# A change to a kernel

A Trainium2 kernel in raw Bass. Each change is traced through the code before it is run; then its result is given, and at the end why.

## The inputs

From the reference program:

~~~python
D_MODEL = 1024
BATCH = 1
SEQ = 1024
DEPTH = 1
ATT_HEADS = 8
ATT_HEAD_DIM = 64
ATT_WIDTH = ATT_HEADS * ATT_HEAD_DIM
Q_BLOCK = 128
FORGET_BIAS_CENTER = 2.0
GM_GROUPS = 4
GM_GROUP_DIM = 128
GM_WIDTH = GM_GROUPS * GM_GROUP_DIM
GM_CHUNK = 128
PEER_HEADS = 8
PEER_KEY_DIM = 256
PEER_HALF = PEER_KEY_DIM // 2
N_KEYS = 128
N_EXPERTS = N_KEYS * N_KEYS
PEER_TOPK = 16
PEER_TOK_BLOCK = 128
IN_COLS = 3 * ATT_WIDTH + ATT_HEADS + 2 * GM_WIDTH + 2 * D_MODEL
SPLIT_POINTS = (ATT_WIDTH, 2 * ATT_WIDTH, 3 * ATT_WIDTH, 3 * ATT_WIDTH + ATT_HEADS,
                3 * ATT_WIDTH + ATT_HEADS + 2 * GM_WIDTH,
                3 * ATT_WIDTH + ATT_HEADS + 2 * GM_WIDTH + D_MODEL)
EPS = 1e-6
kernel_name = "fox_gmlp_peer_adaln_hybrid"
_drawn_inputs = setup_inputs
def setup_inputs(seed: int = 0) -> dict:
    key = jax.random.key(seed)
    ks = jax.random.split(key, 20)
    nrm = jax.random.normal
    L, D = DEPTH, D_MODEL
    return {
        "x": nrm(ks[0], (BATCH, SEQ, D), jnp.float32),
        "c": nrm(ks[1], (BATCH, D), jnp.float32),
        "w_mod": nrm(ks[2], (L, D, 6 * D), jnp.float32) * (0.5 * D ** -0.5),
        "b_mod": nrm(ks[3], (L, 6 * D), jnp.float32) * 0.02,
        "norm1_g": 1.0 + 0.05 * nrm(ks[4], (L, D), jnp.float32),
        "w_in": nrm(ks[5], (L, D, IN_COLS), jnp.float32) * D ** -0.5,
        "b_forget": FORGET_BIAS_CENTER + 0.5 * nrm(ks[6], (L, ATT_HEADS), jnp.float32),
        "ln_v_g": 1.0 + 0.05 * nrm(ks[7], (L, GM_WIDTH), jnp.float32),
        "w_spatial": nrm(ks[8], (L, GM_GROUPS, GM_CHUNK, GM_CHUNK), jnp.float32) * GM_CHUNK ** -0.5,
        "b_spatial": 1.0 + 0.1 * nrm(ks[9], (L, GM_GROUPS, GM_CHUNK), jnp.float32),
        "w_branch_a": nrm(ks[10], (L, ATT_WIDTH, D), jnp.float32) * ATT_WIDTH ** -0.5,
        "w_branch_b": nrm(ks[11], (L, GM_WIDTH, D), jnp.float32) * GM_WIDTH ** -0.5,
        "w_out": nrm(ks[12], (L, D, D), jnp.float32) * D ** -0.5,
        "norm2_g": 1.0 + 0.05 * nrm(ks[13], (L, D), jnp.float32),
        "w_query": nrm(ks[14], (L, D, PEER_HEADS * PEER_KEY_DIM), jnp.float32) * D ** -0.5,
        "sub_keys": nrm(ks[15], (L, PEER_HEADS, 2, N_KEYS, PEER_HALF), jnp.float32) * PEER_HALF ** -0.5,
        "expert_u": nrm(ks[16], (L, N_EXPERTS, D), jnp.float32) * D ** -0.5,
        "expert_v": nrm(ks[17], (L, N_EXPERTS, D), jnp.float32) * PEER_HEADS ** -0.5,
        "final_g": 1.0 + 0.05 * nrm(ks[18], (D,), jnp.float32),
    }
def setup_inputs(seed=0):
    import zlib
    import numpy as np
    out = dict(_drawn_inputs(seed))
    spreads = {}
    factors = {'b_mod': 3.358,
     'norm1_g': 4.522,
     'b_forget': 2.716,
     'ln_v_g': 8.0,
     'b_spatial': 4.318,
     'norm2_g': 14.066}
    for name, (base, spread) in spreads.items():
        noise = np.random.default_rng([zlib.crc32(name.encode()), seed]).standard_normal(out[name].shape)
        drawn = base * np.exp(spread * noise) if base else spread * noise
        out[name] = __import__('jax').numpy.asarray(drawn.astype(out[name].dtype))
    for name, factor in factors.items():
        out[name] = (out[name] * factor).astype(out[name].dtype)
    return out
~~~

## The kernel

This version passes the check below. Parts that the changes do not touch are left out, as marked.

~~~python
from contextlib import ExitStack
import concourse.bass as bass
from concourse import mybir
F32 = mybir.dt.float32
F32R = mybir.dt.float32r
BF16 = mybir.dt.bfloat16
F16 = mybir.dt.float16
U32 = mybir.dt.uint32
ALU = mybir.AluOpType
ACT = mybir.ActivationFunctionType
AX = mybir.AxisListType
P = 128
D = 1024
SEQ = 1024
KD = D // P
TT = SEQ // P
HALF = 512
NH, DH = 8, 64
# ... lines 19 to 21 left out
PH, TOPK, NKEYS = 8, 16, 128
# ... lines 23 to 25 left out
CW = 256
# ... lines 27 to 30 left out
GATHERED = 3
DENSE = SEQ - GATHERED * P
# ... lines 33 to 37 left out
RETRIEVE = "retrieve"
KEEP = 16512
class Core:
    def __init__(self, nc, ctx):
        self.nc, self.ctx, self.kept = nc, ctx, KEEP
        self.early, self.early_sems = ExitStack(), []
        self.second, self.second_sems = ExitStack(), []
        self.psum = ctx.enter_context(nc.psum_tensor("psum", [P, 8, HALF], F32))
        self.bank = [self.psum[:, n, :] for n in range(8)]
    def sem(self, name, lasting=False):
        stack, sems = {False: (self.early, self.early_sems), RETRIEVE: (self.second, self.second_sems)}.get(lasting, (None, None))
        s = (stack or self.ctx).enter_context(self.nc.semaphore(name))
        if stack:
            sems.append(s)
        return s
    def sems(self, name, n, lasting=False):
        return [self.sem(f"{name}{k}", lasting) for k in range(n)]
# ... lines 55 to 57 left out
    def clear_second(self, pool):
        for s in self.second_sems:
            pool.sem_clear(s)
# ... lines 61 to 74 left out
    def at(self, name, kb, shape, dt=F32):
        return self.nc.alloc_sbuf_tensor_at(name, shape, dt, offset=BASE + int(kb * KB))
    def dram(self, name, shape, dt=F32):
        return self.nc.dram_tensor(name, shape, dt, kind="Internal").ap()
def times(eng, n, start=0):
# ... lines 80 to 85 left out
    def __init__(self, core, name, kb_hi, kb_lo, shape):
        self.hi = core.at(name + "_hi", kb_hi, shape, F32R)
        self.lo = core.at(name + "_lo", kb_lo, shape, F32R)
# ... lines 89 to 91 left out
    def __init__(self, core, tag, raw, hi, lo, cw=CW, free=4, lasting=False):
        self.FREE = free
        self.raw = [core.at(f"{tag}_raw{s}", raw[s], [P, KD, cw]) for s in range(2)]
        self.halves = [Halves(core, f"{tag}_w{s}", hi[s], lo[s], [P, KD, cw]) for s in range(2)]
        self.loaded = core.sems(f"{tag}_loaded", 2, lasting)
        self.hi_done = core.sems(f"{tag}_hi_done", 2, lasting)
        self.lo_done = core.sems(f"{tag}_lo_done", 2, lasting)
        self.products = core.sem(f"{tag}_products", lasting)
        self.evicted = core.sem(f"{tag}_evicted", lasting)
    def load(self, sp, s, i, parts, ahead=False):
        if not ahead:
            sp.wait_ge(self.hi_done[s], i + 1)
            sp.wait_ge(self.lo_done[s], i + 1)
        for k, src in parts:
            n = src.shape[0] // P
            sp.dma_start(self.raw[s][:, k:k + n, :], src.rearrange("(k p) n -> p k n", p=P)).then_inc(self.loaded[s], 16)
# ... lines 108 to 121 left out
    def channels_unit(self, nc, pe, bank, s, nb, x, half, unit, kbs=range(KD), xk=0):
# ... lines 123 to 133 left out
def split(nc, hi, lo, src):
    nc.vector.tensor_copy(hi, src)
    nc.vector.drain()
    return nc.vector.tensor_tensor(lo, src, hi.bitcast(F32), ALU.subtract)
# ... lines 138 to 146 left out
    def __init__(self, core, tag, xs, kb_xn, kb_squares, kb_tmp, kb_sums):
        self.xs, self.xn = xs, core.at(f"{tag}_xn", kb_xn, [P, TT, D])
        self.squares = core.at(f"{tag}_squares", kb_squares, [P, D])
        self.tmp = [core.at(f"{tag}_tmp{k}", kb_tmp + 2 * k, [P, HALF]) for k in range(4)]
        self.ss, self.root, self.rstd = (core.at(f"{tag}_s{k}", kb_sums + k / 8, [P, TT]) for k in range(3))
        self.ss_done, self.ms_done, self.root_done, self.xn_done, self.turned, self.affine, self.halved, self.saved = (
            core.sem(f"{tag}_{n}") for n in ("ss_done", "ms_done", "root_done", "xn_done", "turned", "affine", "halved", "saved"))
# ... lines 154 to 175 left out
        self.nc, self.core, self.t = nc, core, t
        self.x, self.w_a, self.w_b, self.w_out, self.x2_dram = x, w_a, w_b, w_out, x2_dram
        self.y, self.yb_hi, self.yb_lo, self.m, self.h2 = y, yb_hi, yb_lo, m, h2
        self.raw = [core.at(f"mg_raw{s}", 168 + 8 * s, [P, KD, CW]) for s in range(2)]
        self.halves = [Halves(core, f"mg_w{s}", 136 - 8 * s, 152 - 8 * s, [P, KD, CW]) for s in range(2)]
        places = ((136, 152), (128, 144), (0, 8), (16, 24))
        self.out_halves = [Halves(core, f"ro_w{c}", *places[c], [P, KD, CW]) for c in range(self.NC)]
        self.gate = [core.at(f"mg_gate{b}", 184 + 8 * b, [P, 2, SEQ]) for b in range(2)]
# ... lines 184 to 191 left out
        self.products, self.evicted = core.sem("mg_products"), core.sem("mg_evicted")
# ... lines 193 to 197 left out
        self.x2_done, self.squared, self.averaged, self.rooted, self.xn_done, self.turned, self.affine, self.halved = (
            core.sem(f"ro_{n}") for n in ("x2_done", "squared", "averaged", "rooted", "xn_done", "turned", "affine", "halved"))
# ... lines 200 to 372 left out
        def turn(tile):
            pe.wait_ge(self.xn_done, tile + 1)
            if tile >= 2:
                pe.wait_ge(self.affine, tile - 1)
            for k in range(KD):
                last = nc.tensor.transpose(self.core.bank[4 + 2 * (tile % 2) + k // 4][:, (k % 4) * P:(k % 4 + 1) * P],
                                           self.xn[tile % 2][:, k * P:(k + 1) * P], self.t.ident[:])
            last.then_inc(self.turned, 1)
# ... lines 381 to 402 left out
def front(nc, core, t, x, c_in, b_mod, norm1_g, norm2_g, ln_v_g, b_forget, norm, ring, ring_g, w_in, w_mod, w_spatial, b_spatial,
# ... lines 404 to 430 left out
    stored, qk_hi = core.sems("pj_stored", 4, True), core.sem("pj_qk_hi")
    ws_in, bs_in, wm_in = core.sem("gm_ws_in"), core.sem("gm_bs_in"), core.sems("gm_wm_in", 2)
    turned, var_done, root_done, wt_done, vn_done, mixed, read = (
        core.sem(f"gm_{n}") for n in ("turned", "var_done", "root_done", "wt_done", "vn_done", "mixed", "read"))
# ... lines 435 to 440 left out
    first = [sum(slot[3] for slot in slots[:n]) for n in range(len(slots) + 1)]
    at_slot = {kind: [n for n, slot in enumerate(slots) if slot[0] == kind][-1] for kind, _, _, _ in groups}
    GV, F, V, LAST = at_slot["gv"], at_slot["f"], at_slot["v"], len(slots) - 1
    TILES = 4 * D // CW
# ... lines 445 to 461 left out
    def place(u):
        return u // TT, u // TT % 2, TT - 1 - u % TT
# ... lines 464 to 473 left out
    with nc.Block() as block:
# ... lines 475 to 893 left out
        def _(act):
# ... lines 895 to 966 left out
            def exp(u):
# ... lines 968 to 971 left out
                nc.scalar.activation(prob[u % 4][:, 0:n], prob[u % 4][:, 0:n], ACT.Exp, bias=neg[:, u % 4:u % 4 + 1],
                                     scale=DH ** -0.5, accum_out=total[:, u % 4:u % 4 + 1]).then_inc(exped, 1)
# ... lines 974 to 1004 left out
        def _(pool):
# ... lines 1006 to 1008 left out
            nc.gpsimd.iota(t.iota16[:], pattern=[[1, TOPK]], base=0, channel_multiplier=0,
                           allow_small_or_imprecise_dtypes=True)
            pool.wait_ge(idsem, 3)
            nc.gpsimd.affine_select(out=t.ident[:], in_=t.ident[:], compare_op=ALU.not_equal, fill=1.0, base=0,
                                    pattern=[[-1, P]], channel_multiplier=1).then_inc(consts, 1)
            nc.gpsimd.affine_select(out=t.mask[:], in_=t.mask[:], compare_op=ALU.is_ge, fill=NEG, base=0,
                                    pattern=[[-1, P]], channel_multiplier=1).then_inc(consts, 1)
            nc.gpsimd.affine_select(out=t.tri[:], in_=t.tri[:], compare_op=ALU.is_ge, fill=0.0, base=0,
                                    pattern=[[1, P]], channel_multiplier=-1).then_inc(consts, 1)
            for use in range(2 * QK_USES):
# ... lines 1019 to 1021 left out
                pool.dma_start(t.qk_dram[0, rows_at, (j // 2) * HALF:(j // 2 + 1) * HALF], staged_r[use % 2][:].bitcast(F32)).then_inc(stored[use % 2], 16)
                pool.wait_ge(ring.evicted, first[QK + c] + j + 1 + ring.FREE)
                pool.dma_start(t.qk_dram[1, rows_at, (j // 2) * HALF:(j // 2 + 1) * HALF],
                               staged_r[2 + use % 2][:].bitcast(F32)).then_inc(stored[2 + use % 2], 16)
            for r in range(2 * GATE_SLOTS):
                pool.wait_ge(ring_g.evicted, r + 1 + ring_g.FREE)
                pool.dma_start(t.gate_dram[(r // 2) * P:(r // 2 + 1) * P, (r % 2) * HALF:(r % 2 + 1) * HALF],
# ... lines 1029 to 1035 stand in the diff
        self.u_rows = expert_u[0].rearrange("(i j) d -> j i d", j=NKEYS)
        self.dram = core.dram("ahead_dram", [self.BLOCKS, P, 2, HD])
        self.turn_bank, self.hide_bank = core.bank[0:2], core.bank[2:4]
        self.un_in, self.stored = core.sems("ah_un_in", 2, True), core.sems("ah_stored", 2, True)
        self.turned, self.hi_out, self.left, self.lo_out, self.hidden, self.gelued = (
            core.sem(f"ah_{n}", True) for n in ("turned", "hi_out", "left", "lo_out", "hidden", "gelued"))
    def place(self, tag, kb_un, kb_g):
        self.un = [self.core.at(f"ah_un_{tag}{m}", kb_un + 4 * m, [P, D]) for m in range(2)]
        self.g = [self.core.at(f"ah_g_{tag}{m}", kb_g + 1.25 * m, [P, HD]) for m in range(2)]
    def ut(self, hh, m, q):
        return hh[:, 4 * q:4 * q + 4, DENSE + m * P:DENSE + (m + 1) * P]
    def load(self, sp, n, m):
        sp.wait_ge(self.turned, n * 2 + 2)
        sp.dma_start(self.un[m][:], self.u_rows[:, bass.ds(n * 8 + 7, 1), :].rearrange("j a d -> j (a d)")).then_inc(self.un_in[m], 16)
    def store(self, sp, n, half):
        sp.wait_ge(self.gelued, n * 2 + (half + 3))
        sp.dma_start(self.dram[bass.ds(n, 1), :, half, :].rearrange("a e t -> e (a t)"), self.g[half][:]).then_inc(self.stored[half], 16)
    def turn(self, pe, n, m, pair):
# ... lines 1054 to 1061 left out
    def leave(self, pe, n, m):
        for q in range(2):
            pe.wait_ge(self.hi_out, n * 2 + (q + 1))
            self.nc.tensor.matmul(self.turn_bank[q].rearrange("p (k n) -> p k n", k=4), self.t.minus[:], self.ut(self.h.hi, m, q),
                                  start=False, stop=True, skip_group_check=True).then_inc(self.left, 1)
    def hide(self, pe, n, m, half):
        pe.wait_ge(self.lo_out, n * 2 + 4)
        pe.wait_ge(self.gelued, n * 2 + (half + 1))
        at, to = slice(DENSE + m * P, DENSE + (m + 1) * P), slice(half * HD, (half + 1) * HD)
        ops = [(a[:, k, at], b[:, k, to]) for a, b in ((self.h.lo, self.h.hi), (self.h.hi, self.h.lo), (self.h.hi, self.h.hi)) for k in range(KD)]
# ... lines 1072 to 1083 stand in the diff
                                      ACT.Copy).then_inc(self.lo_out, 1)
    def gelu(self, act, n, half, first=False):
        act.wait_ge(self.hidden, n * 2 + (half + 5))
        if not first:
            act.wait_ge(self.stored[half], n * 16)
        self.nc.scalar.activation(self.g[half][:], self.hide_bank[half][:, 0:HD], ACT.Gelu_apprx_tanh).then_inc(self.gelued, 1)
# ... lines 1090 to 1095 left out
def retrieve(nc, core, t, ring, sk, sk_in, w_query, h, pick_i, pick_j, gate, ahead, h_rows):
    sk_t = core.at("rt_sk_t", 80, [P, 2 * PH, NKEYS])
    q = [core.at(f"rt_q{s}", 128 + 8 * s, [P, 2, SEQ]) for s in range(2)]
    sc = [core.at(f"rt_sc{s}", 144 + 8 * s, [P, TT, 2, NKEYS]) for s in range(2)]
    rest = core.at("rt_rest", 160, [P, TT, 2, NKEYS])
    NSUM = TOPK + 7 * 8 + 8
# ... lines 1102 to 1105 left out
    best, place = core.at("rt_best", 199, [P, TT, TOPK]), core.at("rt_place", 199.5, [P, TT, TOPK], U32)
# ... lines 1107 to 1111 left out
    placed, apart, hot_done, picked = (core.sem(f"rt_{n}", lasting=RETRIEVE) for n in ("placed", "apart", "hot_done", "picked"))
# ... lines 1113 to 1116 left out
    JOBS = ahead.TAIL
    with nc.Block() as block:
        @block.sync
        def _(sp):
# ... lines 1121 to 1134 left out
        def _(pool):
# ... lines 1136 to 1155 left out
        def _(pe):
# ... lines 1157 to 1162 left out
            with pe.Fori(0, NPAIR) as i:
                for s in range(2):
                    ring.ready(pe, s, i)
                    for half in range(2):
# ... lines 1167 to 1169 left out
                        for m in range(2 * half, 2 * half + 2):
                            pe.wait_ge(sc_copied, i * 8 + (s * 4 + m + 1))
                            for k in range(4):
                                tt, p = 2 * m + k // 2, k % 2
# ... lines 1174 to 1198 left out
        def _(act):
# ... lines 1200 to 1243 left out
            exponentials(NPAIR - 2, 1)
            one_hot(NPAIR - 2, 1)
            chunk(NPAIR - 1, 1, last=True)
# ... lines 1247 to 1261 stand in the diff
            def top16(values, rest, top, top_i, then=None):
                for r in range(len(values)):
                    nc.vector.max(top[r][:, 0:8], values[r])
# ... lines 1265 to 1286 left out
            def combine(s):
# ... lines 1288 to 1295 left out
                left = rest[:].rearrange("p t q k -> p (t q k)")[:, 0:TT * NSUM].rearrange("p (t n) -> p t n", t=TT)
# ... lines 1297 to 1347 left out
            dve.sem_inc(ring.lo_done[0], 1)
# ... lines 1349 to 1351 left out
            locate(0)
            with dve.Fori(0, NPAIR - 1) as i:
                for s in range(2):
# ... lines 1355 to 1503 stand in the diff
    NKEPT = 4
    NU = 2 * (DENSE // P) - NKEPT
    PERIOD = 4
    PER = 4 * PERIOD - 2
# ... lines 1508 to 1515 stand in the diff
    ch = [Halves(core, f"ex_c{s}", 64 + 10 * s, 69 + 10 * s, [P, 2, DENSE]) for s in range(2)]
# ... lines 1517 to 1524 stand in the diff
    un_in, vn_in, w_in = core.sem("ex_un_in"), core.sem("ex_vn_in"), core.sems("ex_w_in", 2)
    u_row_in, v_row_in = core.sems("ex_u_row_in", 3), core.sems("ex_v_row_in", 3)
    turned, u_hi, u_lo, v_hi, v_lo, hidden, gelued, weighed, c_hi, c_lo, summed, added = (
        core.sem(f"ex_{n}") for n in ("turned", "u_hi", "u_lo", "v_hi", "v_lo", "hidden", "gelued", "weighed", "c_hi", "c_lo",
                                      "summed", "added"))
    row_used, dotted, dot_gelued, pre_in, cleared, indexed, carried = (
        core.sem(f"ex_{n}") for n in ("row_used", "dotted", "dot_gelued", "pre_in", "cleared", "indexed", "carried"))
    g_rows = g_row[:].rearrange("p n g -> p (n g)")
    def units(j):
        return 2 if j % PERIOD == PERIOD - 1 else 4
    def before(i, j, n):
        return i * PER + (j // PERIOD * PER + 4 * (j % PERIOD) + n)
    def rows_in(c, k):
        return c * 32 + 16 * (k // 3 + 1)
# ... lines 1539 to 1547 stand in the diff
        sp.wait_ge(v_lo, c + PRIME)
        sp.dma_start(vn[:], v_rows[:, bass.ds(c * 2, 2), :]).then_inc(vn_in, 16)
    def load_w(sp, c, s):
        sp.wait_ge(c_lo, c * 4 + (PRIME - 4))
        sp.dma_start(w[s][:].rearrange("p b n -> p (b n)"),
                     t.w_dram[bass.ds(c, 1)].rearrange("c j b n -> j (c b n)")).then_inc(w_in[s], 16)
# ... lines 1554 to 1557 left out
    HIDE_BANKS, TURN_BANKS, SHARE_BANKS, at = [], [], [], 0
# ... lines 1559 to 1570 left out
    assert at % 4 == 0
    LAST_SHARE_BANKS, at = {}, 0
    for j in range(PERIOD):
        at += (units(j + 1) if j < PERIOD - 1 else 0) + (units(j + 2) if j < PERIOD - 2 else 0)
        LAST_SHARE_BANKS[j] = [(at + n) % 4 for n in range(NU)]
        at += NU
# ... lines 1577 to 1587 stand in the diff
                load_w(sp, c + 2, j % 2)
                load_u(sp, i, j + 2)
                if j == 1:
                    load_pre(sp, i)
                load_v(sp, c + 1)
            with sp.Fori(0, NI) as i:
# ... lines 1594 to 1599 left out
        def _(pool):
# ... lines 1601 to 1603 left out
            def refill(c, s, slot, all_rows, to, col, done):
# ... lines 1605 to 1607 left out
                pool.sem_inc(carried, 1)
                gather(all_rows, to[col % 3], s, col, done[col % 3])
            def rows(c, s, last=False):
                for k in range(3):
                    refill(c, s, 2 * k + 1, u_all, u_row, 3 + k, u_row_in)
                    refill(c, s, 2 * k + 2, v_all, v_row, k, v_row_in)
                for k in range(3):
# ... lines 1615 to 1620 stand in the diff
                gather(u_all, u_row[k], 2, k, u_row_in[k])
            with pool.Fori(0, NSTEP // 2 - 1) as i:
# ... lines 1623 to 1626 left out
        @block.tensor
        def _(pe):
# ... lines 1629 to 1634 stand in the diff
                for k in range(4):
                    kb = (q % 2) * 4 + k
                    last = nc.tensor.transpose(core.bank[bank][:, k * P:(k + 1) * P], un[:, q // 2, kb * P:(kb + 1) * P], t.ident[:])
                last.then_inc(turned, 1)
            def hide(n, bank):
                e, half = n // 2, n % 2
                ops = [(ut(a, e, k), b[:, k, half * HD:(half + 1) * HD])
                       for a, b in ((h.lo, h.hi), (h.hi, h.lo), (h.hi, h.hi)) for k in range(KD)]
                for m, (lhsT, rhs) in enumerate(ops):
                    last = nc.tensor.matmul(core.bank[bank][:, 0:HD], lhsT, rhs, start=m == 0, stop=m == len(ops) - 1)
                last.then_inc(hidden, 1)
            def share(s, n, out, kept):
                tt, dh = n // 2, n % 2
# ... lines 1648 to 1663 left out
            def step(i, j, held, hiding=True, turning=True):
# ... lines 1665 to 1670 left out
                if hiding:
                    u_split(i, j + 1)
                    for n in range(units(j + 1)):
                        hide(n, take("hide", j + 1, n))
                pe.wait_ge(c_lo, i * (4 * PERIOD) + (4 * j + 4 + PRIME))
                pe.wait_ge(v_hi, i * PERIOD + (j + 1 + PRIME))
                pe.wait_ge(v_lo, i * PERIOD + (j + 1 + PRIME))
                for n in range(NU):
                    share(s, NKEPT + n, core.bank[take("share", j, n)], False)
                    if turning and n < units(j + 2):
# ... lines 1681 to 1686 stand in the diff
            for n in range(4):
                hide(n, n)
            for q in range(4):
                freed(0, ("hide", 0, q))
                turn(0, 1, q, q)
# ... lines 1692 to 1701 left out
        @block.scalar
        def _(act):
            act.sem_inc(u_hi, PRIME)
# ... lines 1705 to 1710 stand in the diff
                    nc.scalar.activation(ut(h.hi, q // 2, (q % 2) * 4, 4), core.bank[banks[q]].rearrange("p (k n) -> p k n", k=4),
                                         ACT.Copy).then_inc(u_hi, 1)
            def split_v(c):
                act.wait_ge(vn_in, c * 16 + 16)
                act.wait_ge(summed, c * NU + PRIME)
                nc.scalar.activation(vh.hi[:], vn[:], ACT.Copy).then_inc(v_hi, 1)
            def gelu(i, j, banks):
# ... lines 1718 to 1735 left out
            def step(i, j, turning=True, final=False):
# ... lines 1737 to 1748 left out
                if not final:
                    indices(c + 1, (j + 1) % 2, 2 * ROWS if turning or j < PERIOD - 2 else ROWS)
                if turning:
                    gelu(i, j + 2, HIDE_BANKS[(j + 1) % PERIOD])
# ... lines 1753 to 1758 stand in the diff
            gelu(0, 1, HIDE_BANKS[0])
            with act.Fori(0, NI) as i:
# ... lines 1761 to 1764 left out
        @block.vector
        def _(dve):
            dve.sem_inc(u_lo, PRIME)
            dve.sem_inc(v_lo, PRIME)
# ... lines 1769 to 1777 stand in the diff
                                        ut(h.hi, q // 2, (q % 2) * 4, 4).bitcast(F32), ALU.subtract).then_inc(u_lo, 1)
            def split_v(c):
                dve.wait_ge(v_hi, c + (1 + PRIME))
                nc.vector.tensor_tensor(vh.lo[:], vn[:], vh.hi[:].bitcast(F32), ALU.subtract).then_inc(v_lo, 1)
# ... lines 1782 to 1821 left out
            def add(i, j, turning=True):
# ... lines 1823 to 1840 left out
                    row_dot(c, 5)
                    row_add(c, 2)
# ... lines 1843 to 1848 stand in the diff
            split_v(0)
            weigh(0, 1, 0, dots=0)
            def step(i, j):
                c = i * PERIOD + j
                add(i, j)
# ... lines 1854 to 1868 left out
def finish(nc, core, t, final_g, acc, out):
# ... lines 1870 to 1874 left out
    scaled, summed, squared, averaged, rooted, normed, stored = (
        core.sem(f"fi_{n}") for n in ("scaled", "summed", "squared", "averaged", "rooted", "normed", "stored"))
    with nc.Block() as block:
        @block.sync
        def _(sp):
# ... lines 1880 to 1889 left out
        def _(pool):
            pool.wait_ge(g_in[0], 16)
            for c in range(3, TT, 2):
                nc.gpsimd.tensor_tensor(acc[:, c, :], acc[:, c, :], g2[:], ALU.mult).then_inc(scaled, 1)
        @block.vector
        def _(dve):
# ... lines 1896 to 1926 left out
        def _(act):
# ... lines 1928 to 1937 left out
def decoder_layer(nc, x, c, w_mod, b_mod, norm1_g, w_in, b_forget, ln_v_g, w_spatial, b_spatial, w_branch_a, w_branch_b,
          w_out, norm2_g, w_query, sub_keys, expert_u, expert_v, final_g, out):
    with ExitStack() as ctx:
        core = Core(nc, ctx)
        t = core
        t.ident, t.ident_bf = core.keep("ident", [P, P]), core.keep("ident_bf", [P, P], BF16)
# ... lines 1944 to 1965 left out
        h2 = Halves(core, "h2", 32, 96, [P, KD, SEQ])
# ... lines 1967 to 1979 left out
        pick_i, pick_j, gate = (core.at(f"pick{k}", 184 + 4 * k, [P, TT, P]) for k in range(3))
        ahead = Ahead(nc, core, t, expert_u, h2)
        ahead.place("rt", 24, 0)
# ... lines 1983 to 1996 stand in the diff
def kernel(**inputs):
    import numpy as np
# ... lines 1999 to 2010 left out
~~~

## The check

Each version is built for the chip and then run in the instruction-level simulator with its race detector on. The run must end, and the outputs must be finite and agree with the reference within bounds. A version can fail by a data race, a semaphore race, a deadlock, NaN or inf, wrong values, a read of memory that it has not written, or a refusal by the build. The simulator fills memory that was never written with NaN and refuses most reads of bytes that still belong to an earlier tile.

## Change 1, to the kernel above

~~~diff
--- before.py
+++ after.py
@@ -1029,7 +1029,7 @@
                                staged[r % 4][:]).then_inc(stored[r % 4], 16)
             middle.gpsimd(pool)
 class Ahead:
-    TAIL, EACH, END = 4, 2, 2
+    TAIL = 4
     BLOCKS = NKEYS // 8
     def __init__(self, nc, core, t, expert_u, h):
         self.nc, self.core, self.t, self.h = nc, core, t, h
@@ -1072,12 +1072,13 @@
         for i, (lhsT, rhs) in enumerate(ops):
             last = self.nc.tensor.matmul(self.hide_bank[half][:, 0:HD], lhsT, rhs, start=i == 0, stop=i == len(ops) - 1)
         last.then_inc(self.hidden, 1)
-    def split(self, act, n, m):
+    def upper(self, act, n, m):
         for q in range(2):
             act.wait_ge(self.turned, n * 2 + (q + 5))
             act.wait_ge(self.hidden, n * 2 + 2)
             self.nc.scalar.activation(self.ut(self.h.hi, m, q), self.turn_bank[q].rearrange("p (k n) -> p k n", k=4),
                                       ACT.Copy).then_inc(self.hi_out, 1)
+    def lower(self, act, n, m):
         for q in range(2):
             act.wait_ge(self.left, n * 2 + (q + 1))
             self.nc.scalar.activation(self.ut(self.h.lo, m, q), self.turn_bank[q].rearrange("p (k n) -> p k n", k=4),
@@ -1247,15 +1248,18 @@
             for n in range(2 * GATHERED):
                 act.wait_ge(h_turned, n + 1)
                 nc.scalar.activation(h_rows[:, n // 2, (n % 2) * HALF:(n % 2 + 1) * HALF], core.bank[4 + n % 4], ACT.Copy).then_inc(h_copied, 1)
-            ahead.split(act, 0, 0)
+            ahead.upper(act, 0, 0)
+            ahead.lower(act, 0, 0)
             exponentials(NPAIR - 1, 0)
-            ahead.split(act, 1, 1)
+            ahead.upper(act, 1, 1)
+            ahead.lower(act, 1, 1)
             one_hot(NPAIR - 1, 0)
             for n in range(JOBS):
                 for half in range(2):
                     ahead.gelu(act, n, half, first=n == 0)
                 if n + 2 < JOBS:
-                    ahead.split(act, n + 2, n % 2)
+                    ahead.upper(act, n + 2, n % 2)
+                    ahead.lower(act, n + 2, n % 2)
             exponentials(NPAIR - 1, 1)
         @block.vector
         def _(dve):
@@ -1355,149 +1359,145 @@
                     head(i * 2 + (s + 1), 1 - s)
             head(LAST, 1)
             conclude(LAST, 1, alone=True)
-def scatter(nc, core, t, pick_i, pick_j, gate, g_row, g_gate, ahead):
-    G, B = 16, t.WB
-    NG = B // G
-    JOB0, END0 = ahead.TAIL, ahead.TAIL + ahead.EACH * (DENSE // (2 * B))
-    assert END0 + ahead.END == ahead.BLOCKS
-    it, jt = core.at("sc_it", 168, [P, SEQ], F16), core.at("sc_jt", 170, [P, SEQ], F16)
-    gp = [core.at(f"sc_g{k}", 172 + 2 * k, [P, SEQ], F16) for k in range(2)]
+class Scatter:
+    G = 16
+    def __init__(self, nc, core, t, ahead):
+        self.nc, self.core, self.t, self.ahead = nc, core, t, ahead
+        G, B = self.G, t.WB
+        self.NG, self.GROUPS, self.TILES = B // G, DENSE // G, DENSE // B
+        self.JOBS = ahead.BLOCKS - ahead.TAIL
+        assert 3 * self.JOBS <= self.GROUPS
+        self.it, self.jt = core.at("sc_it", 172, [P, SEQ], F16), core.at("sc_jt", 174, [P, SEQ], F16)
+        self.gp = [core.at(f"sc_g{k}", 176 + 2 * k, [P, SEQ], F16) for k in range(2)]
+        self.iota = core.at("sc_iota", 196, [P, NKEYS, 2], F16)
+        places = [*range(140, 172, 4)]
+        self.hot_j = [core.at(f"sc_hj{s}", places.pop(), [P, G // 2, NKEYS, 2], F16) for s in range(2)]
+        self.hot_i, hot_g0, hot_g1 = ([core.at(f"sc_{n}{s}", places.pop(), [P, G // 2, NKEYS, 2], F16) for s in range(2)]
+                                      for n in ("hi", "hg", "hl"))
+        self.hot_g = [hot_g0, hot_g1]
+        self.w = [core.at(f"sc_w{s}", 64 * s, [P, NKEYS, B]) for s in range(2)]
+        self.copied, self.hot_dve, self.placed, self.evicted = (core.sem(f"sc_{n}") for n in ("copied", "hot_dve", "placed", "evicted"))
+        self.stored = core.sems("sc_stored", 2)
     GATE_SCALE = 2.0 ** 15
-    iota = core.at("sc_iota", 196, [P, NKEYS, 2], F16)
-    places = [*range(140, 164, 4), 176, 180]
-    hot_j = [core.at(f"sc_hj{s}", places.pop(), [P, G // 2, NKEYS, 2], F16) for s in range(2)]
-    hot_i, hot_g0, hot_g1 = ([core.at(f"sc_{n}{s}", places.pop(), [P, G // 2, NKEYS, 2], F16) for s in range(2)]
-                             for n in ("hi", "hg", "hl"))
-    hot_g = [hot_g0, hot_g1]
-    w = [core.at(f"sc_w{s}", 64 * s, [P, NKEYS, B]) for s in range(2)]
-    turned, copied, iota_done = (core.sem(f"sc_{n}") for n in ("turned", "copied", "iota_done"))
-    hot_dve, placed, evicted = (core.sem(f"sc_{n}") for n in ("hot_dve", "placed", "evicted"))
-    stored, w_free = core.sems("sc_stored", 2), core.sems("sc_w_free", 2)
-    with nc.Block() as block:
-        @block.gpsimd
-        def _(pool):
-            nc.gpsimd.iota(iota[:], pattern=[[1, NKEYS], [0, 2]], base=0, channel_multiplier=0,
-                           allow_small_or_imprecise_dtypes=True).then_inc(iota_done, 1)
-            pool.wait_ge(iota_done, 1)
-            core.clear_second(pool)
-        @block.tensor
-        def _(pe):
-            for a, src in enumerate((pick_i, pick_j, gate)):
-                for half in range(2):
-                    for k in range(4):
-                        last = nc.tensor.transpose(core.bank[2 * a + half][:, k * P:(k + 1) * P], src[:, half * 4 + k, :], t.ident[:])
-                last.then_inc(turned, 1)
-        @block.scalar
-        def _(act):
-            for a, dst in enumerate((it, jt)):
-                act.wait_ge(turned, a + 1)
-                nc.scalar.activation(dst[:], core.psum[:, 2 * a:2 * a + 2, :].rearrange("p b n -> p (b n)"), ACT.Copy)
-        @block.vector
-        def _(dve):
-            for g in range(GATHERED):
-                tile = TT - GATHERED + g
-                nc.vector.scalar_tensor_tensor(out=g_row[:, :, g], in0=pick_i[:, tile, :], scalar=float(NKEYS),
-                                               in1=pick_j[:, tile, :], op0=ALU.mult, op1=ALU.add)
-                nc.vector.tensor_copy(g_gate[:, :, g], gate[:, tile, :])
-            dve.wait_ge(turned, 3)
-            left = core.psum[:, 4:6, :].rearrange("p b n -> p (b n)")
-            nc.vector.tensor_scalar(gp[0][:], left, GATE_SCALE, None, ALU.mult)
+    def prepare(self, pick_i, pick_j, gate, g_row, g_gate):
+        nc, core, t = self.nc, self.core, self.t
+        turned, iota_done = core.sem("sc_turned"), core.sem("sc_iota_done")
+        with nc.Block() as block:
+            @block.gpsimd
+            def _(pool):
+                nc.gpsimd.iota(self.iota[:], pattern=[[1, NKEYS], [0, 2]], base=0, channel_multiplier=0,
+                               allow_small_or_imprecise_dtypes=True).then_inc(iota_done, 1)
+                pool.wait_ge(iota_done, 1)
+                core.clear_second(pool)
+            @block.tensor
+            def _(pe):
+                for a, src in enumerate((pick_i, pick_j, gate)):
+                    for half in range(2):
+                        for k in range(4):
+                            last = nc.tensor.transpose(core.bank[2 * a + half][:, k * P:(k + 1) * P], src[:, half * 4 + k, :], t.ident[:])
+                    last.then_inc(turned, 1)
+            @block.scalar
+            def _(act):
+                for a, dst in enumerate((self.it, self.jt)):
+                    act.wait_ge(turned, a + 1)
+                    nc.scalar.activation(dst[:], core.psum[:, 2 * a:2 * a + 2, :].rearrange("p b n -> p (b n)"), ACT.Copy)
+            @block.vector
+            def _(dve):
+                for g in range(GATHERED):
+                    tile = TT - GATHERED + g
+                    nc.vector.scalar_tensor_tensor(out=g_row[:, :, g], in0=pick_i[:, tile, :], scalar=float(NKEYS),
+                                                   in1=pick_j[:, tile, :], op0=ALU.mult, op1=ALU.add)
+                    nc.vector.tensor_copy(g_gate[:, :, g], gate[:, tile, :])
+                dve.wait_ge(turned, 3)
+                left = core.psum[:, 4:6, :].rearrange("p b n -> p (b n)")
+                nc.vector.tensor_scalar(self.gp[0][:], left, self.GATE_SCALE, None, ALU.mult)
+                dve.drain()
+                nc.vector.scalar_tensor_tensor(out=self.gp[1][:], in0=left, scalar=self.GATE_SCALE, in1=self.gp[0][:],
+                                               op0=ALU.mult, op1=ALU.subtract)
+    def job(self, k):
+        n = self.ahead.TAIL + k
+        return n, n % 2
+    def pairs(self, v, g):
+        return v[:, g * self.G:(g + 1) * self.G].rearrange("p (a b) -> p a b", b=2).unsqueeze(2).to_broadcast(
+            [P, self.G // 2, NKEYS, 2])
+    def vector(self, dve):
+        nc = self.nc
+        keys = self.iota[:].unsqueeze(1).to_broadcast([P, self.G // 2, NKEYS, 2])
+        for g in range(self.GROUPS):
+            s = g % 2
+            if g >= 2:
+                dve.wait_ge(self.placed, g - 1)
+            nc.vector.tensor_tensor(self.hot_j[s][:], keys, self.pairs(self.jt, g), ALU.is_equal)
+            nc.vector.tensor_tensor(self.hot_i[s][:], keys, self.pairs(self.it, g), ALU.is_equal)
             dve.drain()
-            nc.vector.scalar_tensor_tensor(out=gp[1][:], in0=left, scalar=GATE_SCALE, in1=gp[0][:],
-                                           op0=ALU.mult, op1=ALU.subtract)
-    with nc.Block() as block:
-        def pairs(v, i, g):
-            return v[:, bass.ds(i * 2 * B + g * G, G)].rearrange("p (a b) -> p a b", b=2).unsqueeze(2).to_broadcast(
-                [P, G // 2, NKEYS, 2])
-        keys = iota[:].unsqueeze(1).to_broadcast([P, G // 2, NKEYS, 2])
-        @block.vector
-        def _(dve):
-            with dve.Fori(0, DENSE // (2 * B)) as i:
-                for g in range(2 * NG):
-                    dve.wait_ge(placed, i * 2 * NG + (g + 1))
-                    nc.vector.tensor_tensor(hot_j[g % 2][:], keys, pairs(jt, i, g), ALU.is_equal)
-                    nc.vector.tensor_tensor(hot_i[g % 2][:], keys, pairs(it, i, g), ALU.is_equal)
-                    dve.drain()
-                    nc.vector.tensor_tensor(hot_g[0][g % 2][:], hot_j[g % 2][:], pairs(gp[0], i, g), ALU.mult)
-                    nc.vector.tensor_tensor(hot_g[1][g % 2][:], hot_j[g % 2][:], pairs(gp[1], i, g),
-                                            ALU.mult).then_inc(hot_dve, 1)
-        @block.tensor
-        def _(pe):
-            pe.sem_inc(placed, 2)
-            with pe.Fori(0, DENSE // (2 * B)) as i:
-                for g in range(2 * NG):
-                    pe.wait_ge(hot_dve, i * 2 * NG + (g + 1))
-                    for q in range(G // 4):
-                        pe.wait_ge(evicted, i * 2 * NG * 4 + (g * 4 + q + 1))
-                        for tt in range(4):
-                            pair, one = (q * 4 + tt) // 2, tt % 2
-                            for k in range(2):
-                                last = nc.tensor.matmul(core.bank[4 + q][:, tt * P:(tt + 1) * P],
-                                                        hot_g[1 - k][g % 2][:, pair, :, one], hot_i[g % 2][:, pair, :, one],
-                                                        start=k == 0, stop=k == 1)
-                        last.then_inc(copied, 1)
-                    last = pe.drain().then_inc(placed, 1)
-                    n, m = i * 2 + (JOB0 + g // 4), g // 4
-                    if g % 4 == 0:
-                        ahead.turn(pe, n, m, i + JOB0 // 2)
-                    elif g % 4 == 1:
-                        ahead.leave(pe, n, m)
-                    else:
-                        ahead.hide(pe, n, m, g % 4 - 2)
-            ahead.turn(pe, END0, 0, END0 // 2)
-            ahead.leave(pe, END0, 0)
-            for half in range(2):
-                if half == 0:
-                    ahead.turn(pe, END0 + 1, 1, END0 // 2)
+            nc.vector.tensor_tensor(self.hot_g[0][s][:], self.hot_j[s][:], self.pairs(self.gp[0], g), ALU.mult)
+            nc.vector.tensor_tensor(self.hot_g[1][s][:], self.hot_j[s][:], self.pairs(self.gp[1], g), ALU.mult).then_inc(self.hot_dve, 1)
+    def tensor(self, pe):
+        nc, ahead = self.nc, self.ahead
+        n, m = self.job(0)
+        ahead.turn(pe, n, m, n // 2)
+        ahead.leave(pe, n, m)
+        for g in range(self.GROUPS):
+            pe.wait_ge(self.hot_dve, g + 1)
+            for q in range(self.G // 4):
+                if g >= 1:
+                    pe.wait_ge(self.evicted, 4 * (g - 1) + q + 1)
+                for tt in range(4):
+                    pair, one = (q * 4 + tt) // 2, tt % 2
+                    for k in range(2):
+                        last = nc.tensor.matmul(self.core.bank[4 + q][:, tt * P:(tt + 1) * P],
+                                                self.hot_g[1 - k][g % 2][:, pair, :, one], self.hot_i[g % 2][:, pair, :, one],
+                                                start=k == 0, stop=k == 1)
+                last.then_inc(self.copied, 1)
+            pe.drain().then_inc(self.placed, 1)
+            k = g // 3
+            if k < self.JOBS and g % 3 < 2:
+                ahead.hide(pe, *self.job(k), g % 3)
+            if k + 1 < self.JOBS and g % 3 >= 1:
+                n, m = self.job(k + 1)
+                if g % 3 == 1:
+                    ahead.turn(pe, n, m, n // 2)
                 else:
-                    ahead.leave(pe, END0 + 1, 1)
-                ahead.hide(pe, END0, 0, half)
-            for half in range(2):
-                ahead.hide(pe, END0 + 1, 1, half)
-        @block.scalar
-        def _(act):
-            act.sem_inc(evicted, 4)
-            with act.Fori(0, DENSE // (2 * B)) as i:
-                for g in range(2 * NG):
-                    s = g // NG
-                    if g % NG == 0:
-                        act.wait_ge(w_free[s], i + 1)
-                    for q in range(G // 4):
-                        act.wait_ge(copied, i * 2 * NG * 4 + (g * 4 + q + 1))
-                        b0 = (g % NG) * G + q * 4
-                        nc.scalar.activation(w[s][:, :, b0:b0 + 4], core.bank[4 + q].rearrange(
-                            "p (t j) -> p j t", t=4), ACT.Copy,
-                                             scale=1.0 / GATE_SCALE).then_inc(evicted, 1)
-                    n, m = i * 2 + (JOB0 + g // 4), g // 4
-                    if g % 4 == 1:
-                        ahead.split(act, n, m)
-                    elif g % 4 >= 2:
-                        ahead.gelu(act, n, g % 4 - 2)
-            ahead.split(act, END0, 0)
-            ahead.split(act, END0 + 1, 1)
-            for n in range(END0, END0 + 2):
-                for half in range(2):
-                    ahead.gelu(act, n, half)
-        @block.sync
-        def _(sp):
-            for s in range(2):
-                sp.sem_inc(w_free[s], 1)
-            for m in range(2):
-                ahead.load(sp, JOB0 + m, m)
-            with sp.Fori(0, DENSE // (2 * B)) as i:
-                for s in range(2):
-                    ahead.load(sp, i * 2 + (JOB0 + 2 + s), s)
-                    for half in range(2):
-                        ahead.store(sp, i * 2 + (JOB0 + s), half)
-                    sp.wait_ge(evicted, i * 2 * NG * 4 + ((s + 1) * NG * 4 + 4))
-                    sp.dma_start(t.w_dram[:, :, bass.ds(i * 2 + s, 1), :].rearrange("c j b n -> j c (b n)"),
-                                 w[s][:].rearrange("p (c e) t -> p c (e t)", e=2)).then_inc(stored[s], 16)
-                    sp.wait_ge(stored[s], (i + 1) * 16)
-                    sp.sem_inc(w_free[s], 1)
-            for n in range(END0, END0 + 2):
-                for half in range(2):
-                    ahead.store(sp, n, half)
-def experts(nc, core, t, expert_u, expert_v, h, h_rows, acc, g_row, g_gate, ahead):
+                    ahead.leave(pe, n, m)
+    def scalar(self, act):
+        ahead = self.ahead
+        ahead.upper(act, *self.job(0))
+        ahead.lower(act, *self.job(0))
+        for g in range(self.GROUPS):
+            tile = g // self.NG
+            s = tile % 2
+            if g % self.NG == 0 and tile >= 2:
+                act.wait_ge(self.stored[s], tile // 2 * 16)
+            for q in range(self.G // 4):
+                act.wait_ge(self.copied, 4 * g + q + 1)
+                b0 = (g % self.NG) * self.G + q * 4
+                self.nc.scalar.activation(self.w[s][:, :, b0:b0 + 4], self.core.bank[4 + q].rearrange("p (t j) -> p j t", t=4), ACT.Copy,
+                                          scale=1.0 / self.GATE_SCALE).then_inc(self.evicted, 1)
+            k = g // 3
+            if k < self.JOBS and g % 3 < 2:
+                ahead.gelu(act, self.job(k)[0], g % 3)
+            if k + 1 < self.JOBS and g % 3 >= 1:
+                (ahead.upper if g % 3 == 1 else ahead.lower)(act, *self.job(k + 1))
+    def sync(self, sp, next_u):
+        ahead = self.ahead
+        for k in range(2):
+            ahead.load(sp, *self.job(k))
+        for g in range(self.GROUPS):
+            tile, k = g // self.NG, g // 3
+            if k < self.JOBS and g % 3 < 2:
+                ahead.store(sp, self.job(k)[0], g % 3)
+            if k + 3 < self.JOBS and g % 3 == 1:
+                ahead.load(sp, *self.job(k + 3))
+            if g == self.GROUPS - self.NG:
+                next_u(sp)
+            if g % self.NG == self.NG - 1:
+                sp.wait_ge(self.evicted, 4 * (g + 1))
+                sp.dma_start(self.t.w_dram[:, :, tile:tile + 1, :].rearrange("c j b n -> j c (b n)"),
+                             self.w[tile % 2][:].rearrange("p (c e) t -> p c (e t)", e=2)).then_inc(self.stored[tile % 2], 16)
+    def stored_all(self, eng):
+        for s in range(2):
+            eng.wait_ge(self.stored[s], self.TILES // 2 * 16)
+def experts(nc, core, t, expert_u, expert_v, h, h_rows, acc, g_row, g_gate, ahead, scatter):
     PRIME = 24
     NSTEP = NKEYS // 2
     NB = DENSE // t.WB
@@ -1508,8 +1508,8 @@
     LAGGING = PERIOD - 2
     ROWS = 2 * GATHERED
     SLOTS = 2 * ROWS
-    un = core.at("ex_un", 164, [P, 2, D])
-    vn = core.at("ex_vn", 188, [P, 2, D])
+    un = core.at("ex_un", 188, [P, 2, D])
+    vn = core.at("ex_vn", 164, [P, 2, D])
     vh = Halves(core, "ex_v", 172, 180, [P, 2, D])
     w = [core.at(f"ex_w{s}", 84 + 5 * s, [P, NB, 2 * t.WB]) for s in range(2)]
     act_out = [core.at(f"ex_g{s}", 196 + 1.25 * s, [P, HD]) for s in range(2)]
@@ -1517,8 +1517,8 @@
     pre = core.at("ex_pre", 0, [P, 2, HD])
     u_row = [core.at(f"ex_u_row{k}", 140 + 4 * k, [P, D]) for k in range(3)]
     v_row = [core.at(f"ex_v_row{k}", 152 + 4 * k, [P, D]) for k in range(3)]
-    row = [core.at(f"ex_row{s}", 94 + s / 16, [P, 2 * ROWS], U32) for s in range(3)]
-    dot, act_dot, coef = (core.at(f"ex_{n}", 94.25 + k / 16, [P, ROWS]) for k, n in enumerate(("dot", "act_dot", "coef")))
+    row = [core.at(f"ex_row{s}", 199.5 + s / 16, [P, 2 * ROWS], U32) for s in range(3)]
+    dot, act_dot, coef = (core.at(f"ex_{n}", 199.6875 + k / 16, [P, ROWS]) for k, n in enumerate(("dot", "act_dot", "coef")))
     u_rows = expert_u[0].rearrange("(i j) d -> j i d", j=NKEYS)
     v_rows = expert_v[0].rearrange("(i j) d -> j i d", j=NKEYS)
     gates = g_gate[:].rearrange("p n g -> p (n g)")
@@ -1539,9 +1539,10 @@
     def ut(hh, e, k, n=1):
         at = slice(DENSE + e * P, DENSE + (e + 1) * P)
         return hh[:, k, at] if n == 1 else hh[:, k:k + n, at]
-    def load_u(sp, i, j):
+    def load_u(sp, i, j, first=False):
         c, n = i * PERIOD + j, units(j) // 2
-        sp.wait_ge(turned, before(i, j, PRIME))
+        if not first:
+            sp.wait_ge(turned, before(i, j, PRIME))
         sp.dma_start(un[:, 0:n, :], u_rows[:, bass.ds(c * 2, n), :]).then_inc(un_in, 16)
     def load_v(sp, c):
         sp.wait_ge(v_hi, c + PRIME)
@@ -1577,11 +1578,13 @@
     with nc.Block() as block:
         @block.sync
         def _(sp):
+            scatter.sync(sp, lambda sp: load_u(sp, 0, 0, True))
+            load_u(sp, 0, 1)
+            sp.wait_ge(scatter.placed, scatter.GROUPS)
+            load_v(sp, 0)
+            scatter.stored_all(sp)
             load_w(sp, 0, 0)
-            load_u(sp, 0, 0)
             load_w(sp, 1, 1)
-            load_u(sp, 0, 1)
-            load_v(sp, 0)
             for half in range(2):
                 sp.wait_ge(ahead.stored[half], ahead.BLOCKS * 16)
             def step(i, j, c):
@@ -1615,6 +1618,7 @@
                     if not last:
                         refill(c, s, 2 * k + 7, u_all, u_row, ROWS + k, u_row_in)
                     refill(c, s, 2 * k + 8, v_all, v_row, 3 + k, v_row_in)
+            pool.wait_ge(scatter.placed, scatter.GROUPS)
             pool.wait_ge(indexed, 1)
             pool.sem_inc(carried, 1)
             for k in range(3):
@@ -1629,6 +1633,7 @@
             pe.sem_inc(turned, PRIME)
             pe.sem_inc(hidden, PRIME)
             pe.sem_inc(summed, PRIME)
+            scatter.tensor(pe)
             def turn(i, j, q, bank):
                 if q == 0:
                     pe.wait_ge(un_in, i * (PERIOD * 16) + (j * 16 + 16))
@@ -1681,6 +1686,8 @@
                         turn(i, j + 2, n, take("turn", j + 2, n))
                     if n < NKEPT:
                         share(s, n, core.bank[4 + n], True)
+            pe.wait_ge(ahead.lo_out, 2 * ahead.BLOCKS + 2)
+            pe.wait_ge(ahead.gelued, 2 * ahead.BLOCKS + 2)
             for q in range(4):
                 turn(0, 0, q, q)
             u_split(0, 0)
@@ -1705,6 +1712,7 @@
             act.sem_inc(v_hi, PRIME)
             act.sem_inc(gelued, PRIME)
             act.sem_inc(c_hi, PRIME)
+            scatter.scalar(act)
             def split_u(i, j, banks, quads=None):
                 for q in quads or range(units(j)):
                     act.wait_ge(turned, before(i, j, q + 1 + PRIME))
@@ -1753,6 +1761,9 @@
             indices(0, 2)
             indices(0, 0)
             split_u(0, 0, range(4))
+            for half in range(2):
+                act.wait_ge(ahead.stored[half], ahead.BLOCKS * 16)
+            scatter.stored_all(act)
             gelu(0, 0, range(4))
             split_u(0, 1, range(4))
             split_v(0)
@@ -1769,9 +1780,9 @@
             dve.sem_inc(c_lo, PRIME)
             dve.sem_inc(added, PRIME)
             dve.sem_inc(weighed, PRIME)
+            scatter.vector(dve)
+            dve.wait_ge(scatter.evicted, 4 * scatter.GROUPS)
             nc.vector.memset(core.psum[:, 4:8, :].rearrange("p b n -> p (b n)"), 0.0).then_inc(cleared, 1)
-            nc.vector.memset(acc[:, NKEPT // 2:TT, :].rearrange("p t d -> p (t d)"), 0.0)
-            dve.drain()
             def split_u(i, j, q, bank):
                 dve.wait_ge(u_hi, before(i, j, q + 1 + PRIME))
                 nc.vector.tensor_tensor(ut(h.lo, q // 2, (q % 2) * 4, 4), core.bank[bank].rearrange("p (k n) -> p k n", k=4),
@@ -1843,6 +1854,9 @@
                 dve.drain()
             for q in range(4):
                 split_u(0, 0, q, q)
+            dve.wait_ge(scatter.stored[0], scatter.TILES // 2 * 16)
+            nc.vector.memset(acc[:, NKEPT // 2:TT, :].rearrange("p t d -> p (t d)"), 0.0)
+            dve.drain()
             weigh(0, 0, 0)
             for q in range(4):
                 split_u(0, 1, q, q)
@@ -1983,14 +1997,15 @@
         h_rows = core.at("h_rows", 128, [P, GATHERED, D])
         retrieve(nc, core, t, ring_q, sk, sk_in, w_query, h2, pick_i, pick_j, gate, ahead, h_rows)
         core.end_early()
-        ahead.place("sc", 184, 192)
+        ahead.place("sc", 180, 197)
         t.WB = 64
         t.w_dram = core.dram("w_dram", [NKEYS // 2, P, DENSE // t.WB, 2 * t.WB])
         g_row, g_gate = core.at("g_row", 200, [P, P, GATHERED]), core.at("g_gate", 201.5, [P, P, GATHERED])
-        scatter(nc, core, t, pick_i, pick_j, gate, g_row, g_gate, ahead)
+        scatter = Scatter(nc, core, t, ahead)
+        scatter.prepare(pick_i, pick_j, gate, g_row, g_gate)
         core.end_second()
         acc = core.at("acc", 0, [P, TT, D])
-        experts(nc, core, t, expert_u, expert_v, h2, h_rows, acc, g_row, g_gate, ahead)
+        experts(nc, core, t, expert_u, expert_v, h2, h_rows, acc, g_row, g_gate, ahead, scatter)
         finish(nc, core, t, final_g, acc, out)
 _INS = ["x", "c", "w_mod", "b_mod", "norm1_g", "w_in", "b_forget", "ln_v_g", "w_spatial", "b_spatial", "w_branch_a",
         "w_branch_b", "w_out", "norm2_g", "w_query", "sub_keys", "expert_u", "expert_v", "final_g"]
~~~

### Trace

1. Hunks in order.
 - `Ahead`: `EACH`, `END` dropped; `split` becomes `upper` (writes `h.hi`, incs `hi_out`) and `lower` (writes `h.lo`, incs `lo_out`).
 - `retrieve` ACT: three calls rewritten as upper+lower.
 - `scatter` becomes `Scatter`: SBUF `it/jt/gp` 172–180, hot buffers 140–172, `w` 0 and 64, iota 196; banks 0–3 (ahead) and 4–7 (scatter); sems `copied`, `hot_dve`, `placed`, `evicted`, `stored`. Loops are now unrolled; `w_free` and the priming of `evicted` and `placed` go.
 - `experts`: `un` to 188, `vn` to 164, `row`/`dot` to 199.5; `load_u` gains `first`; SP, Pool, PE, ACT and DVE gain scatter work and waits; the `acc` memset moves.
 - Caller: `ahead.place("sc", 180, 197)`, `Scatter`, `prepare`, extra argument.

2. `upper`/`lower` against the old `split`. The old body ran the two `hi_out` activations, then the two `lo_out` ones. Calling upper then lower gives the same stream, so `retrieve` is unchanged. Primes follow from the waits: `upper` waits `turned` at `n*2+q+5` (prime 4), `gelu` waits `hidden` at `n*2+half+5` (prime 4), `store` waits `gelued` at `n*2+half+3` (prime 2), `hide` waits `lo_out` at `n*2+4` (prime 2).

3. Constants. DENSE = 1024 - 384 = 640; NG = 64/16 = 4; GROUPS = 40; TILES = 10; BLOCKS = 16; TAIL = 4; JOBS = 12; 36 <= 40 holds. Job k is block n = 4+k, m = k%2.

4. SBUF in the merged block. Each hot buffer is 8*128*2*2 = 4096 bytes, so eight fill 140–172; `h_rows` ends at 140. `it/jt/gp` fill 172–180. `ahead.un` is 180–188, `ahead.g` 197–199.5, iota 196–196.5. Expert `un` 188–196 covers `pick_j` and `gate`, last read in `prepare`, an earlier block. `row` is 48 bytes at 64-byte steps from 199.5, and `coef` ends before 199.875, under `g_row` at 200. No clash among buffers that live together.

5. Are the reused regions guarded? `vn` 164–172 covers hot_j; SP waits `placed` for 40 before `load_v(sp, 0)`. The DVE reads of hot_j precede the `hot_dve` that PE waited on. `u_row`/`v_row` 140–164: Pool waits `placed` 40. `act_out` 196–198.5 covers iota and part of `ahead.g`: for iota, ACT has waited `copied` 160, which PE raises after waiting for the last `hot_dve`; for `ahead.g`, ACT waits both `ahead.stored` at 256 before `gelu(0, 0, ...)`. `acc` and `pre` inside 0–32: the `acc` memset waits `stored[0]` at 80 = 5 tiles*16. `ch` and expert `w` lie in 64–94; `load_w` comes after `stored_all`. These close.

6. Group handshake. DVE g=0,1 run freely; g=2 waits `placed` 1, g=39 waits 38. PE g=1, q=0 waits `evicted` 1, the first eviction; g=39, q=3 waits 156. ACT waits `copied` 4g+q+1, last 160. `w` slot: tile 2 waits `stored[0]` 16, tile 9 waits `stored[1]` 64. Removing the primes is matched by the `g >= 2`, `g >= 1` and `tile >= 2` guards. SP sends tile 0 after `evicted` 16, at g=3. Consistent.

7. Does PE and ACT order for the jobs cycle? PE: turn(4), leave(4); g0 hide(4,0); g1 hide(4,1), turn(5); g2 leave(5); g3 hide(5,0). ACT: upper(4), lower(4); g0 gelu(4,0); g1 gelu(4,1), upper(5); g2 lower(5). `upper(5)` waits `hidden` 12 = prime 4 + blocks 0..3, met. `leave(5)` waits `hi_out` 11 and 12, supplied by upper(5). `hide(5,0)` waits `lo_out` 14 and `gelued` 11; both are supplied by earlier ACT work. No cycle between these two.

8. Now the SP supply of `ahead.un`. The prologue is `for k in range(2): ahead.load(sp, *self.job(k))`, which loads blocks 4 and 5. In the loop: `if k + 3 < self.JOBS and g % 3 == 1: ahead.load(sp, *self.job(k + 3))`.
 - g=1, k=0: loads job 3 = block 7, m=1.
 - g=4, k=1: loads job 4 = block 8, m=0.
 - g=25, k=8: loads job 11 = block 15, m=1.
 - g=28, k=9: 12 < 12 is false.
 Is job 2 (block 6) loaded anywhere? The prologue stops at 1 and the loop begins at 3. The old code loaded `JOB0 + m` (4, 5), then `i*2 + JOB0+2+s` from 6 to 15, so block 6 came from the scatter stage; `retrieve` is unchanged there and the old scatter's first loads were 4 and 5. Block 6 has no load.

9. Follow the counts. Blocks 0..5 give three loads per slot: `un_in[0]` = 48, `un_in[1]` = 48. `load(7)` waits `turned` at 7*2+2 = 16 = prime 4 + 12, met once block 5 is turned at PE g=1; it raises `un_in[1]` to 64. At SP g=3 and g=4 the stores of block 5 pass after its gelus. Then `load(8)` waits `turned` at 18, which needs block 6 turned.
 PE reaches block 6 at g=4: k=1, k+1=2, `ahead.turn(pe, 6, 0, 3)`. The body's lines are left out. Its `pair` argument is n//2 and `un_in` is incremented 16 per load of one slot, so a wait for the load of pair 3 is 3*16+16 = 64 on `un_in[0]`, which stands at 48. The only next increment of `un_in[0]` is `load(8)`, itself held on `turned` 18. PE waits for SP and SP for PE.

10. Can another party break it? ACT at g=4 runs upper(6), waiting `turned` at 17, so it stops too. DVE stops at g=7, whose wait is `placed` 6, as PE has finished only groups 0..4. Pool waits `placed` 40. Nothing else increments `un_in[0]` or `turned`. If the unseen body had no such wait, block 6 would be turned from block 4's old rows, giving wrong values; but a DMA-filled buffer with a dedicated semaphore and a pair index points to the wait, and the passing version could not be race-free without it.

11. Remaining places. After scatter, `lo_out` 34 and `gelued` 34 equal prime 2 + 2*16, and `ahead.stored` 256 = 16*16; all are right only if twelve jobs finish. `memset` of banks 4–7 waits `evicted` 160, the last eviction. The Trainium skill's PSUM page makes two engines on one bank and quadrant an error; ahead uses banks 0–3 and scatter 4–7, with semaphore handovers, so that is not the first fault.

12. Weighing. The missing load of block 6 is independent of schedule: its turn needs a fourth load of slot 0, and the next load of that slot needs the turn. The one reservation is the hidden wait inside `turn`. Layout, group handshake and guards close. Forecast: the run stops in scatter group 4 with PE on `un_in[0]` and SP on `turned`, a deadlock.

Verdict before the run: it deadlocks (chance of passing: 3 in 100).

### Result

The version deadlocked.

~~~text
DeadlockException: Deadlock detected!
simulate(): machine quiescent with 7 timeline(s) still parked — deadlock:
  Core 0: PE waits for SP, SP waits for PE.
  The program has branches, so an instruction said to be still to come may never run.
  Core 0: PE is stuck at I-11674 (EventSemaphore, just before kernel.py:1059): ah_un_in0 (Sem226) is 48 and must be >= 64. SP I-10794 (DMACopy, kernel.py:1049) would add 16, but SP is stuck at it; 3 more instructions would add to it.
  Core 0: SP is stuck at I-10794 (DMACopy, kernel.py:1049): ah_turned (Sem230) is 16 and must be >= 18. PE I-11678 (Matmult, kernel.py:1059) would add 1, but comes 4 instructions after I-11674, where PE is stuck; 19 more instructions would add to it.
  Core 0: DVE is stuck at I-16249 (TensorTensor, kernel.py:1430): sc_placed (Sem251) is 5 and must be >= 6. PE I-11721 (Drain, just before kernel.py:1065) would add 1, but comes 42 instructions after I-11674, where PE is stuck; 34 more instructions would add to it.
  Core 0: ACT is stuck at I-15286 (EventSemaphore, just before kernel.py:1079): ah_turned (Sem230) is 16 and must be >= 17. PE I-11678 (Matmult, kernel.py:1059) would add 1, but comes 4 instructions after I-11674, where PE is stuck; 19 more instructions would add to it.
  Core 0: PL is stuck at I-11042 (EventSemaphore, just before kernel.py:1606): sc_placed (Sem251) is 5 and must be >= 40. PE I-11721 (Drain, just before kernel.py:1065) would add 1, but comes 42 instructions after I-11674, where PE is stuck; 34 more instructions would add to it.
~~~

## Trying a fix

Step 8 found this fault and step 9 the cycle: PE wants `ah_un_in0` at 64 but holds 48, and SP, inside `load` of block 8, wants `ah_turned` at 18 but holds 16. The prologue's `range(2)` must cover job 2, because the loop's first load is `k + 3`.

~~~diff
--- before.py
+++ after.py
@@ -1481,5 +1481,5 @@
     def sync(self, sp, next_u):
         ahead = self.ahead
-        for k in range(2):
+        for k in range(3):
             ahead.load(sp, *self.job(k))
         for g in range(self.GROUPS):
~~~

Block 6 is now loaded after `turned` 14, which PE reaches by turning block 4 before group 0. Jobs 0 to 11 then load once each, six per slot, bringing each `un_in` to 128. Each `k + 3` load waits for the turn of job k + 1 in the same group, so no cycle is added. The risk is a fault in the later handover to the experts, which the run had not reached; the printed guards there appear to close. Chance of passing: 80 in 100.

The patched version passed the check.

The run confirms that the third prologue load ends the cycle and that the later hand-over to the experts holds in the simulator; the patched version was not run on a chip. The patch cures the fault, adds no order beyond `load`'s own wait, and keeps the three-job distance. Loading `k + 2` in the loop, with its bound changed to match, would also supply block 6, but would give up that distance.

## Why change 1 failed

The rule comes from the code and the message: a wait needs an increment that does not depend on it. Before the change the two prologue loads, `JOB0 + m`, met the loop's first load, `i * 2 + (JOB0 + 2 + s)`, without a gap: blocks 4 and 5, then 6 to 15. These are real semaphore waits in the program, so a chip would hang too.

The trace in hindsight. The cause was reached before the run. Step 8 decided it by listing the loaded jobs and finding job 2 missing, and step 9 gave the exact counts of both waits.

Steps 9 and 10 rested on the left-out body of `turn`, inferring its wait from the pair argument. The message settles that doubt, since PE is parked on `ah_un_in0`. It also confirms the stops of ACT, DVE and Pool in step 10.

The placement and guards of steps 4 to 6 and the final counts of step 11 lay beyond the deadlock or were not tested by it. The patched version passing the simulator is what bears them out.

To carry over. When a rolled prefetch loop is rewritten as a prologue plus an in-loop load at `k + d`, list the indices loaded: the prologue must cover every job from 0 to d-1. A gap is a fault in itself. If the consumer waits for the missing load, and the next load into that buffer waits for the consumer, it is a deadlock, as here.
